# A change to a kernel

A Trainium2 kernel in raw Bass. Each change is traced through the code before it is run; then its result is given, and at the end why.

## The inputs

From the reference program:

~~~python
D_MODEL = 1024
BATCH = 1
SEQ = 1024
DEPTH = 1
CHUNK = 64
EPS = 1e-6
D_MIX = D_MODEL
SB_HEADS = 8
SB_HEAD_DIM = 64
SB_WIDTH = SB_HEADS * SB_HEAD_DIM
SB_QBLOCK = 128
GDN_HEADS = 4
GDN_HEAD_DIM = 128
GDN_WIDTH = GDN_HEADS * GDN_HEAD_DIM
CONV_WIDTH = 4
SB_QKV_COLS = 3 * SB_WIDTH
GDN_QKV_COLS = 3 * GDN_WIDTH
GDN_GATE_COLS = GDN_WIDTH
IN_COLS = SB_QKV_COLS + GDN_QKV_COLS + GDN_GATE_COLS + 2 * GDN_HEADS
PEER_HEADS = 8
N_KEYS = 128
N_EXPERTS = N_KEYS * N_KEYS
PEER_TOPK = 16
PEER_QDIM = 256
PEER_HALF = PEER_QDIM // 2
PEER_TOKEN_BLOCK = 128
kernel_name = "hybrid_sbattn_gdn_peer_layer"
_drawn_inputs = setup_inputs
def setup_inputs(seed: int = 0) -> dict:
    key = jax.random.key(seed)
    ks = jax.random.split(key, 18)
    f32 = jnp.float32
    nrm = lambda k, shape, sc: jax.random.normal(k, shape, f32) * sc
    dt = jnp.exp(jax.random.uniform(ks[8], (DEPTH, GDN_HEADS), f32, np.log(1e-3), np.log(1e-1)))
    return {
        "x": jax.random.normal(ks[0], (BATCH, SEQ, D_MODEL), f32),
        "norm1_w": 1.0 + nrm(ks[1], (DEPTH, D_MODEL), 0.02),
        "w_in": nrm(ks[2], (DEPTH, D_MODEL, IN_COLS), D_MODEL ** -0.5),
        "sb_q_norm_w": 1.0 + nrm(ks[3], (DEPTH, SB_HEAD_DIM), 0.02),
        "sb_k_norm_w": 1.0 + nrm(ks[4], (DEPTH, SB_HEAD_DIM), 0.02),
        "sb_out_norm_w": 1.0 + nrm(ks[5], (DEPTH, SB_WIDTH), 0.02),
        "gdn_conv_w": nrm(ks[6], (DEPTH, CONV_WIDTH, GDN_QKV_COLS), CONV_WIDTH ** -0.5),
        "gdn_a_log": jnp.log(jax.random.uniform(ks[7], (DEPTH, GDN_HEADS), f32, 1.0, 16.0)),
        "gdn_dt_bias": dt + jnp.log(-jnp.expm1(-dt)),
        "gdn_out_norm_w": 1.0 + nrm(ks[9], (DEPTH, GDN_HEAD_DIM), 0.02),
        "w_out": nrm(ks[10], (DEPTH, D_MIX, D_MODEL), D_MIX ** -0.5),
        "norm2_w": 1.0 + nrm(ks[11], (DEPTH, D_MODEL), 0.02),
        "peer_w_q": nrm(ks[12], (DEPTH, D_MODEL, PEER_HEADS * PEER_QDIM), D_MODEL ** -0.5),
        "peer_sub_keys_1": nrm(ks[13], (DEPTH, PEER_HEADS, N_KEYS, PEER_HALF), PEER_HALF ** -0.5),
        "peer_sub_keys_2": nrm(ks[14], (DEPTH, PEER_HEADS, N_KEYS, PEER_HALF), PEER_HALF ** -0.5),
        "peer_u": nrm(ks[15], (DEPTH, N_EXPERTS, D_MODEL), D_MODEL ** -0.5),
        "peer_v": nrm(ks[16], (DEPTH, N_EXPERTS, D_MODEL), PEER_TOPK ** -0.5),
    }
def setup_inputs(seed=0):
    import zlib
    import numpy as np
    out = dict(_drawn_inputs(seed))
    spreads = {}
    factors = {'sb_q_norm_w': 5.4,
     'sb_k_norm_w': 6.286,
     'sb_out_norm_w': 10.346,
     'gdn_out_norm_w': 15.937,
     'norm2_w': 13.164}
    for name, (base, spread) in spreads.items():
        noise = np.random.default_rng([zlib.crc32(name.encode()), seed]).standard_normal(out[name].shape)
        drawn = base * np.exp(spread * noise) if base else spread * noise
        out[name] = __import__('jax').numpy.asarray(drawn.astype(out[name].dtype))
    for name, factor in factors.items():
        out[name] = (out[name] * factor).astype(out[name].dtype)
    return out
~~~

## The kernel

This version passes the check below. Parts that the changes do not touch are left out, as marked.

~~~python
import math
from contextlib import ExitStack
import concourse.bass as bass
from concourse import mybir
F32 = mybir.dt.float32
BF16 = mybir.dt.bfloat16
U32 = mybir.dt.uint32
ALU = mybir.AluOpType
ACT = mybir.ActivationFunctionType
AX = mybir.AxisListType
P = 128
S, D = 1024, 1024
NB = S // P
# ... lines 14 to 17 left out
SBW, GW = SBH * SBD, GH * GD
COL_SV = 2 * SBW
COL_G = 3 * SBW
COL_GATE = COL_G + 3 * GW
# ... lines 22 to 27 stand in the diff
BIG = 3e38
GELU_C = 0.044715
GELU_S = math.sqrt(2.0 / math.pi)
SEG = 2
ST = SEG * P
NSEG = NB // SEG
PAIR_COLS = {"g": COL_G, "v": COL_G + 8 * P, "s": 0, "a": COL_SV, "z": COL_GATE}
PAIRS = [("g", 0), ("s", 0), ("v", 0), ("g", 1), ("s", 1), ("a", 0), ("g", 2), ("s", 2), ("v", 1), ("g", 3), ("s", 3),
         ("a", 1), ("z", 0), ("z", 1)]
NP = len(PAIRS)
CH = [(kind, 2 * c + j) for kind, c in PAIRS for j in range(2)]
NCH = len(CH)
PW = 2
PW_FIRST = 4
RU, RV, RC = 5, 4, 6
def number(kinds, n):
    return sum(CH[m][0] in kinds for m in range(n + 1))
# ... lines 45 to 50 left out
def needs_tokens(n):
    return CH[n][0] == "v" or (CH[n][0] == "g" and CH[n][1] >= GH)
def stored(n):
    return CH[n][0] != "v"
def token_count(n):
    return sum(needs_tokens(m) for m in range(n + 1))
def stores_before(n, slot):
    return sum(stored(m) for m in range(slot, n, 4))
NORMS, CONVS, SILUS, TOKS = norm_count(NCH - 1), conv_count(NCH - 1), silu_count(NCH - 1), token_count(NCH - 1)
def v_slot(m):
    tail = m - SLOTS * (NB - 1)
    return m % RV if tail < 0 else tail % (RU + RV)
def v_filled(m):
    tail = m - SLOTS * (NB - 1)
# ... lines 65 to 67 left out
    return tail // (RU + RV) + 1 + (SLOTS * (NB - 1) // RV if slot < RV else 0)
def u_filled(k):
    return len(range(k, SLOTS * NB, RU))
def steps_before(b):
    return b * (b + 1) // 2
def loads_before(b, slot):
    return sum(len(range(slot, m + 1, 2)) for m in range(b))
# ... lines 75 to 125 stand in the diff
    x_blk = x[0].rearrange("(n p) d -> n p d", p=P)
    out_blk = out[0].rearrange("(n p) d -> n p d", p=P)
    u_rows, v_rows = peer_u[0], peer_v[0]
    def scratch(name, shape):
        return nc.dram_tensor(name, shape, F32, kind="Internal").ap()
    d_w = scratch("d_w", (NP, P, KC * 256))
    d_qT = scratch("d_qT", (NB, P, 4, P))
    d_kT = scratch("d_kT", (NB, P, 4, P))
    d_v = scratch("d_v", (NB, P, SBW))
    d_gqT = scratch("d_gqT", (NB, P, GH, P))
    d_gkT = scratch("d_gkT", (NB, P, GH, P))
    d_gk = scratch("d_gk", (NB, P, GH, P))
    d_gv = scratch("d_gv", (NB, P, GH, P))
    d_gate = scratch("d_gate", (NB, P, GW))
    d_ab = scratch("d_ab", (NB, P, 2 * GH))
    d_subT = scratch("d_subT", (P, 2 * PH, NK))
    d_h = scratch("d_h", (NB, P, D))
    ctx = ExitStack()
    with ctx:
        def sb(name, shape, dt=F32):
            return ctx.enter_context(nc.sbuf_tensor(name, shape, dt))
        def sem(name):
            return ctx.enter_context(nc.semaphore(name))
# ... lines 149 to 157 left out
        iota16 = sb("iota16", [P, TOPK])
# ... lines 159 to 175 left out
        gates = [sb(f"gates{p}", [P, SLOTS]) for p in range(2)]
# ... lines 177 to 182 left out
        zz = ctx.enter_context(nc.psum_tensor("zz", [P, 2 * HALF], F32))
        rr = ctx.enter_context(nc.psum_tensor("rr", [P, 2 * HALF], F32))
        ox = ctx.enter_context(nc.psum_tensor("ox", [P, 2 * HALF], F32))
        va = ctx.enter_context(nc.psum_tensor("va", [P, 2 * HALF], F32))
        def bank(t, n):
            return t[:, n * HALF:(n + 1) * HALF]
        def heads(ap, h):
            return ap.rearrange("p (h c) -> p h c", h=h)
# ... lines 191 to 221 left out
        def T(n, m=1):
            return work[:, n * 512:(n + m) * 512]
        gqT, gkT, gk, gv, gate = (T(n) for n in range(5))
        subT = heads(T(0, 4), 2 * PH)
        qT, kT_t, v_t = T(5), [T(6), T(22)], [T(7), T(23)]
        x_in = T(5, 2)
        W = 8
        t_xt, t_p = T(W), T(W + 1)
        t_x = [t_xt, T(21)]
        t_dt, t_at, t_qd, t_vb, t_kbg, t_kd = (T(W + n) for n in range(2, 8))
        t_T, t_TT, t_u, t_wT, t_vn = (T(W + n) for n in range(8, 13))
        att_l, att_sp, att_u = [T(W), T(W + 3)], [T(W + 1), T(W + 4)], [T(W + 2), T(W + 5)]
        sq_att, sq_gdn = T(W + 6), T(W + 7)
        mixT = T(W, 2)
        h_sb = T(W + 2, 2)
        sq_h = T(W + 4, 2)
        hnT = T(W + 6, 2)
# ... lines 239 to 246 stand in the diff
        top_i = small[:, 256:512].bitcast(U32).rearrange("p (h c k) -> p h c k", h=PH, c=2)
        top_f = small[:, 512:768].rearrange("p (h c k) -> p h c k", h=PH, c=2)
# ... lines 249 to 255 stand in the diff
        e2 = small[:, 1408:1536].rearrange("p (h k) -> p h k", h=PH)
        g_sel = sm[:, 0:8]
        ex_in = sm[:, 8:24]
        ex = sm[:, 24:40]
# ... lines 260 to 263 left out
        gsum = sm[:, 160:168]
# ... lines 265 to 278 left out
        turned, turned_copied = sem("turned"), sem("turned_copied")
# ... lines 280 to 285 left out
        g_split, g_summed, ex_ready, ex_done = sem("g_split"), sem("g_summed"), sem("ex_ready"), sem("ex_done")
# ... lines 287 to 312 left out
        h_done, h_stored, h_squared, h_meaned, h_seeded = (sem("h_done"), sem("h_stored"), sem("h_squared"),
                                                           sem("h_meaned"), sem("h_seeded"))
        hn_done, hn_turned, hnT_act, hnT_dve = sem("hn_done"), sem("hn_turned"), sem("hnT_act"), sem("hnT_dve")
        pq_done, pq_copied, sub_in_b = sem("pq_done"), sem("pq_copied"), sem("sub_in_b")
        sc_done, sc_copied = sem("sc_done"), sem("sc_copied")
        best_shifted, best_exp = sem("best_shifted"), sem("best_exp")
# ... lines 319 to 324 left out
        h_back, y_done, y_stored = sem("h_back"), sem("y_done"), sem("y_stored")
# ... lines 326 to 339 left out
        def slot_of(g, j):
            if g == 0:
                return j % PW_FIRST, j // PW_FIRST
            first = len(range(j % PW, NP, PW_FIRST))
# ... lines 344 to 347 left out
        def _(sp):
# ... lines 349 to 370 left out
            def projection(g):
                b0 = SEG * g
                ahead = PW_FIRST if g == 0 else PW
                for n in range(NCH + 7):
                    m = n - 7
                    if m >= 0 and needs_tokens(m):
                        t = token_count(m) - 1
                        dst = d_gv if CH[m][0] == "v" else d_gk
                        sp.wait_ge(turned_copied, TOKS * g + t + 1)
# ... lines 380 to 387 left out
                    if 0 <= m < NCH and stored(m):
                        kind, c = CH[m]
# ... lines 390 to 394 left out
                        else:
                            dst = d_v if kind == "a" else d_gate
# ... lines 397 to 401 left out
            def projection_stored(g):
                for n in range(4):
                    sp.wait_ge(o_stored[n], 16 * stores_before(NCH, n) * (g + 1))
                for n in range(2):
                    sp.wait_ge(tok_stored[n], 16 * (TOKS // 2) * (g + 1))
                sp.wait_ge(ab_stored, 16 * SEG * (g + 1))
            def key_loads(b, j):
                t = steps_before(b) + j
                if j >= 2:
                    sp.wait_ge(z_done[0], t - 1)
# ... lines 412 to 417 stand in the diff
                    sp.wait_ge(pv_done[1], t - 1)
                sp.dma_start(v_t[j % 2], d_v[b - j]).then_inc(vj_landed[j % 2], 16)
            def mix_loads(b):
                if b:
                    sp.wait_ge(mix_done, b)
                    sp.wait_ge(sc_done, 4 * b)
                for dst, src in ((ab_in[:, :], d_ab), (gkT, d_gkT), (gqT, d_gqT), (gk, d_gk), (gv, d_gv)):
                    s2 = src[b] if len(src.shape) == 3 else src[b].rearrange("p h c -> p (h c)")
# ... lines 426 to 431 left out
            def mix_tail(b):
# ... lines 433 to 435 left out
                sp.dma_start(norm2b, norm2_w[0:1, :].to_broadcast([P, D])).then_inc(n2_landed, 16)
# ... lines 437 to 440 left out
                sp.dma_start(T(0, 4), d_subT.rearrange("p h k -> p (h k)")).then_inc(sub_in_b, 16)
                sp.wait_ge(h_done, b + 1)
                sp.dma_start(d_h[b], h_sb).then_inc(h_stored, 16)
# ... lines 444 to 452 left out
            for n, keys in enumerate((peer_sub_keys_1, peer_sub_keys_2)):
                sp.dma_start(heads(sub_in[n], PH), keys[0].rearrange("h k d -> k h d")).then_inc(sub_landed, 16)
# ... lines 455 to 460 left out
            for n in range(2):
                sp.wait_ge(sub_copied, n + 1)
                sp.dma_start(d_subT.rearrange("p (h c) k -> p h c k", c=2)[:, :, n, :],
                             heads(sub_out[n], PH)).then_inc(sub_stored, 16)
# ... lines 465 to 485 left out
            sp.wait_ge(y_stored, 64 * NB)
        @block.gpsimd
        def _(pool):
# ... lines 489 to 538 left out
            def gather_v(n):
                b, s = divmod(n, SLOTS)
                if s == 0:
                    pool.wait_ge(idxT_ready, b + 1)
                slot, times = v_slot(n), v_filled(n)
                if slot >= RV and times == 1:
                    pool.wait_ge(dotted, SLOTS * NB)
                elif b == NB - 1 and s >= RU + RV:
                    pool.wait_ge(v_used, n - RU - RV + 1)
                elif n >= RV:
                    pool.wait_ge(v_used, n - RV + 1)
                t = 32 * (s % 4) + s // 4
                g.indirect_dma_start(v_row(n), None, v_rows,
                                     bass.IndirectOffsetOnAxis(idxT[b % 3][:, t:t + 1], 0)).then_inc(
                                         v_landed[slot] if slot < RV else u_landed[slot - RV], 16)
# ... lines 554 to 564 stand in the diff
            act.preload_act_table_set("natural_log_exp_and_others")
            columns, here = [0], [-1]
            def point(*name):
                here[0] += 1
                i = here[0]
                assert POINTS[i] == name, (POINTS[i], name)
                if i in GELU:
                    act.wait_ge(gelu_arg, GELU[i] + 1)
                    a.activation(gelu_t[:, :], gelu_t[:, :], ACT.Exp, scale=-2.0 * GELU_S).then_inc(gelu_exp, 1)
                if i in TURN:
                    act.wait_ge(w_turned, TURN[i] + 1)
# ... lines 576 to 582 stand in the diff
                    h_reload(DONE[i - 3] + 1)
            def quarter_rows(rows, q):
                return rows.rearrange("(k j) (q c) -> q j k c", k=4, q=4)[q]
            def by_quarter(buf, q):
                return buf[32 * q:32 * q + 32, :].rearrange("j (k c) -> j k c", k=4)
            def h_reload(n):
                if n:
                    act.wait_ge(y_stored, 64 * n)
                act.wait_ge(h_stored, 16 * (n + 1))
# ... lines 592 to 597 left out
            def columns_to(n):
                while columns[0] < n:
                    m = columns[0]
                    columns[0] += 1
                    b, s = divmod(m, SLOTS)
                    if s == 0:
                        act.wait_ge(w_copied, b + 1)
                    if m >= RC:
                        act.wait_ge(v_used, m - RC + 1)
                    k, g = s % 4, s // 4
                    a.activation(column[:, m % RC, :], onehot[:, 31 - g:63 - g], ACT.Copy,
                                 scale=wT[b % 2][:, 32 * k + g:32 * k + g + 1]).then_inc(column_done, 1)
# ... lines 610 to 613 left out
            def projection(g):
# ... lines 615 to 620 left out
                a.activation(y8[:, 0:1], ss8[:, 0:1], ACT.Copy).then_inc(x_squared, 1)
# ... lines 622 to 634 left out
                for n in range(NCH + 9):
                    if n < NCH:
                        act.wait_ge(projected, NCH * g + n + 1)
                        if CH[n][0] in "saz":
                            if n >= 7:
                                act.wait_ge(normed, NCH * g + n - 6)
                            a.activation(s_ring[n % 7], mm_bank[n % 2], ACT.Copy).then_inc(evacuated, 1)
                        else:
# ... lines 643 to 645 left out
                            a.activation(cb[c % 2][:, 3:3 + ST], mm_bank[n % 2], ACT.Copy).then_inc(evacuated, 1)
# ... lines 647 to 685 left out
                    if 0 <= m < NCH and needs_tokens(m):
                        t = token_count(m) - 1
                        act.wait_ge(turned, TOKS * g + t + 1)
                        if t >= 2:
                            act.wait_ge(tok_stored[t % 2], 16 * ((TOKS // 2) * g + t // 2))
                        a.activation(tok_ring[t % 2], tr_bank, ACT.Copy).then_inc(turned_copied, 1)
# ... lines 692 to 700 left out
                for n in range(2):
                    act.wait_ge(tok_stored[n], 16 * (TOKS // 2) * (g + 1))
                act.wait_ge(ab_stored, 16 * SEG * (g + 1))
            def mixing(b):
                t0 = steps_before(b)
                def at(name, k):
                    if b:
                        point(name, b, k)
# ... lines 709 to 712 left out
                a.activation(t_qd, bank(zz, 0), ACT.Exp).then_inc(qd_exp, 1)
# ... lines 714 to 717 left out
                a.activation(t_T, bank(ox, 1), ACT.Copy).then_inc(tt_copied, 1)
                at("start", 2)
                for lv in range(1, 6):
                    act.wait_ge(p_done, 5 * b + lv)
                    a.activation(t_p, bank(zz, 0), ACT.Copy).then_inc(p_copied, 1)
# ... lines 723 to 725 left out
                a.activation(t_wT, bank(ox, 1), ACT.Copy).then_inc(uw_copied, 1)
# ... lines 727 to 729 left out
                if b >= 2:
                    act.wait_ge(dotted, SLOTS * (b - 1))
                a.activation(hn_t[b % 2][:, 512:1024], bank(ox, 0), ACT.Copy).then_inc(og_copied, 1)
# ... lines 733 to 749 left out
                at("mix", 0)
# ... lines 751 to 753 left out
                a.activation(mixT[:, 0:512], bank(rr, 0), ACT.Copy).then_inc(mixT_act, 1)
# ... lines 755 to 758 left out
                act.drain()
                a.activation(yh, ssh, ACT.Copy).then_inc(h_squared, 1)
                act.wait_ge(h_meaned, b + 1)
                seed(yh, msh, h_seeded)
# ... lines 763 to 781 stand in the diff
                if b >= 3:
# ... lines 783 to 789 stand in the diff
                a.activation(sub_out[n], (rr, zz)[n][:, :], ACT.Copy).then_inc(sub_copied, 1)
            for b in range(NB):
                if segment_before(b) is not None:
                    projection(segment_before(b))
                mixing(b)
            for n in range(len(POINTS)):
                if POINTS[n][0] == "last":
                    point(*POINTS[n])
            y_store(NB - 1)
        @block.vector
        def _(dve):
            v = nc.vector
            used, here = [0], [-1]
            def point(*name):
                here[0] += 1
                i = here[0]
                assert POINTS[i] == name, (POINTS[i], name)
# ... lines 807 to 815 stand in the diff
                if i + 1 in GELU:
                    b = SLOTS * (GELU[i + 1] + 1)
                dots_to(a + int(share * (b - a)))
            def spread(ap, h, n):
                return ap.unsqueeze(2).to_broadcast([P, h, n])
            def every(ap, h):
                return ap.unsqueeze(1).to_broadcast([P, h, ap.shape[1]])
            def newton(r, y, ms, a):
# ... lines 824 to 827 left out
                v.scalar_tensor_tensor(r, a, -3.0, y, ALU.add, ALU.mult)
                dve.drain()
            def one_over_one_plus(e):
                v.tensor_scalar(e, e, 1.0, BIG, ALU.add, ALU.min)
# ... lines 832 to 834 left out
            def dots_to(n):
                while used[0] < n:
                    m = used[0]
                    used[0] += 1
                    b, s = divmod(m, SLOTS)
                    dve.wait_ge(u_landed[m % RU], 16 * (m // RU + 1))
                    v.scalar_tensor_tensor(u_ring[:, m % RU, :], u_ring[:, m % RU, :], 1.0, hn_t[b % 2][:, :], ALU.mult, ALU.mult,
                                           accum_out=dots[:, s:s + 1]).then_inc(dotted, 1)
            def projection(g):
                dve.wait_ge(x_squared, g + 1)
                v.tensor_scalar(ms8, ss8, 1.0 / D, EPS, ALU.mult, ALU.add).then_inc(x_meaned, 1)
# ... lines 846 to 857 left out
                for n in range(SEG):
                    dve.wait_ge(x_turned, SEG * g + n + 1)
                    v.tensor_tensor(xT[:, 4:8, n * P:(n + 1) * P], heads(bank(rr if n else zz, 1), 4),
                                    spread(n1w[:, 4:8], 4, P), ALU.mult).then_inc(xT_dve, 1)
                for n in range(NCH + 9):
# ... lines 863 to 876 left out
                    if 0 <= m < NCH and CH[m][0] in "gvz":
                        c = silu_count(m) - 1
                        dve.wait_ge(silu_log, SILUS * g + c + 1)
                        v.scalar_tensor_tensor(e_ring[c % 2], s_ring[m % 7], 0.0, e_ring[c % 2], ALU.min,
                                               ALU.subtract).then_inc(silu_arg, 1)
# ... lines 882 to 887 left out
                    if 0 <= m < NCH:
                        kind, ck = CH[m]
# ... lines 890 to 906 left out
                        if m >= 4 and needs_tokens(m - 4):
                            dve.wait_ge(turned, TOKS * g + token_count(m - 4))
# ... lines 909 to 932 left out
                dve.wait_ge(turned_copied, TOKS * (g + 1))
                for n in range(2):
                    dve.wait_ge(tok_stored[n], 16 * (TOKS // 2) * (g + 1))
                dve.wait_ge(ab_stored, 16 * SEG * (g + 1))
            def mixing(b):
                t0 = steps_before(b)
                beta = ab_in[:, GH:2 * GH]
                mix = hn_t[b % 2][:, :]
                def at(name, k):
                    if b:
                        point(name, b, k)
                def midway(share):
                    if b:
                        between(share)
                dve.wait_ge(gdn_landed, 96 * (b + 1))
                v.tensor_copy(g_sel[0:64, 0:4], ab_in[0:64, 0:4])
                v.tensor_copy(g_sel[64:128, 4:8], ab_in[64:128, 0:4]).then_inc(g_split, 1)
# ... lines 950 to 957 left out
                v.tensor_tensor(ex_in[64:128, 4:8], ex_in[64:128, 12:16], ex_in[64:128, 0:4], ALU.subtract).then_inc(ex_ready, 1)
                v.tensor_tensor(heads(t_xt, 4), every(ident[:, :], 4), spread(ex_in[:, 0:4], 4, P), ALU.mult)
                v.tensor_tensor(heads(t_p, 4), every(ident[:, :], 4), spread(beta, 4, P), ALU.mult).then_inc(diags_ready, 1)
# ... lines 961 to 984 left out
                v.tensor_tensor(heads(t_TT, 4), every(ident[:, :], 4), heads(t_xt, 4), ALU.subtract).then_inc(tt_first, 1)
                def level(lv):
                    v.tensor_tensor(heads(t_x[lv % 2], 4), heads(t_at, 4), every(levels[:, lv, :], 4), ALU.mult).then_inc(x_ready, 1)
                level(1)
                at("start", 2)
                for lv in range(1, 6):
                    if lv < 5:
                        if lv > 1:
                            dve.wait_ge(corr_done, 5 * b + lv - 1)
# ... lines 994 to 996 left out
                        dve.wait_ge(t_corr_done, 4 * b + lv)
                        v.tensor_tensor(t_T, t_T, bank(zz, 1), ALU.subtract).then_inc(t_ready, 1)
                    dve.wait_ge(corr_done, 5 * b + lv)
                    v.tensor_tensor(t_TT, t_TT, bank(rr, 0), ALU.subtract).then_inc(tt_ready, 1)
                    at("level", lv - 1)
                dve.wait_ge(uw_copied, b + 1)
                for c in range(2):
                    r = slice(64 * c, 64 * c + 64)
                    dve.wait_ge(ws_done, 2 * b + c + 1)
                    v.tensor_tensor(t_vn[r, :], t_u[r, :], bank(zz, 0)[r, :], ALU.subtract).then_inc(vn_ready, 1)
# ... lines 1007 to 1014 left out
                for j in range(b + 1):
                    t, first = t0 + j, j == 0
                    for hg in range(2):
# ... lines 1018 to 1027 left out
                        v.scalar_tensor_tensor(att_u[hg], bank(zz, hg), 0.0, att_l[hg], ALU.min,
                                               ALU.subtract).then_inc(z_used[hg], 1)
# ... lines 1030 to 1051 left out
                v.tensor_scalar(ms12[:, 8:12], ss12[:, 8:12], 1.0 / GD, EPS, ALU.mult, ALU.add).then_inc(o_meaned, 1)
# ... lines 1053 to 1059 left out
                v.tensor_tensor(mix[:, 512:1024], mix[:, 512:1024], gate, ALU.mult).then_inc(mix_done, 1)
                dve.wait_ge(mix_turned, b + 1)
                v.tensor_copy(mixT[:, 512:1024], bank(rr, 1)).then_inc(mixT_dve, 1)
# ... lines 1063 to 1066 left out
                v.tensor_tensor(h_sb, zz[:, :], x_in, ALU.add).then_inc(h_done, 1)
                dve.wait_ge(h_squared, b + 1)
                v.tensor_scalar(msh, ssh, 1.0 / D, EPS, ALU.mult, ALU.add).then_inc(h_meaned, 1)
                dve.wait_ge(h_seeded, b + 1)
                newton(rh, yh, msh, ah)
                v.tensor_scalar(rh, rh, -0.5, None, ALU.mult)
                dve.drain()
                dve.wait_ge(n2_landed, 16 * (b + 1))
                v.scalar_tensor_tensor(mix, h_sb, rh, norm2b, ALU.mult, ALU.mult).then_inc(hn_done, 1)
# ... lines 1076 to 1084 stand in the diff
                    for h, c in four:
                        v.max(top_v[:, h, c, 0:8], sc[:, h, c, :])
                    dve.drain()
                    for h, c in four:
                        v.max_index(top_i[:, h, c, 0:8], top_v[:, h, c, 0:8], sc[:, h, c, :])
                    dve.drain()
                    midway(0.5)
                    for h, c in four:
                        v.match_replace(sc[:, h, c, :], top_v[:, h, c, 0:8], sc[:, h, c, :], -BIG)
                    dve.drain()
                    for h, c in four:
                        v.max(top_v[:, h, c, 8:16], sc[:, h, c, :])
# ... lines 1097 to 1109 stand in the diff
                        v.max(best[:, h, 0:8], flat[:, h, :])
                    dve.drain()
                    for h in hs:
                        v.max_index(ci[:, h, 0:8], best[:, h, 0:8], flat[:, h, :])
                    dve.drain()
                    midway(0.5)
                    for h in hs:
                        v.match_replace(flat[:, h, :], best[:, h, 0:8], flat[:, h, :], -BIG)
                    dve.drain()
                    for h in hs:
                        v.max(best[:, h, 8:16], flat[:, h, :])
# ... lines 1121 to 1159 stand in the diff
                dve.drain()
                v.tensor_scalar(gelu_t[:, :], gelu_t[:, :], GELU_C, 1.0, ALU.mult, ALU.add)
                dve.drain()
                v.tensor_tensor(gelu_t[:, :], gelu_t[:, :], dots[:, :], ALU.mult)
# ... lines 1164 to 1171 left out
                v.tensor_tensor(act_w[:, :], gelu_t[:, :], gates[b % 2][:, :], ALU.mult).then_inc(act_done, 1)
            def add_rows(b):
                dve.wait_ge(h_back, 64 * (b + 1))
                dve.wait_ge(v_used, SLOTS * (b + 1))
                v.tensor_tensor(y_buf[:, :], va[:, :], y_buf[:, :], ALU.add).then_inc(y_done, 1)
# ... lines 1177 to 1180 left out
            for b in range(NB):
                if segment_before(b) is not None:
                    projection(segment_before(b))
                mixing(b)
            for n in range(len(POINTS)):
                if POINTS[n][0] == "last":
                    point(*POINTS[n])
        @block.tensor
        def _(pe):
            t_ = nc.tensor
            summed_v, here, unread = [0], [-1], []
            def point(*name):
                here[0] += 1
                i = here[0]
                assert POINTS[i] == name, (POINTS[i], name)
# ... lines 1196 to 1201 stand in the diff
                a, b = V_ROWS[here[0]] if here[0] >= 0 else 0, V_ROWS[here[0] + 1]
                rows_to(a + int(share * (b - a)))
            def weights_read():
                while unread:
                    pe.wait_ge(w_copied, unread.pop() + 1)
            def mm(out_, lhsT, rhs, start=True, stop=True):
                return t_.matmul(out_, lhsT, rhs, start=start, stop=stop, skip_group_check=True)
# ... lines 1209 to 1212 left out
            def rows_to(n):
                while summed_v[0] < n:
                    m = summed_v[0]
                    summed_v[0] += 1
                    b, s = divmod(m, SLOTS)
# ... lines 1218 to 1235 left out
            def projection(g):
                for n in range(SEG):
                    pe.wait_ge(x_scaled, SEG * g + n + 1)
                    turn((rr if n else zz)[:, :], x_seg[:, n, :], KC).then_inc(x_turned, 1)
                pe.wait_ge(xT_act, SEG * (g + 1))
                pe.wait_ge(xT_dve, SEG * (g + 1))
                for n in range(NCH + 9):
                    if n < NCH:
                        kind, c = CH[n]
# ... lines 1245 to 1256 left out
                    if 0 <= m < NCH and CH[m][0] in "gs":
# ... lines 1258 to 1261 left out
                        mm(ss_bank[c % 3], (ones if CH[m][0] == "g" else mean64)[:, :], sq_ring[c % 2]).then_inc(summed, 1)
                    m = n - 7
                    if 0 <= m < NCH and needs_tokens(m):
# ... lines 1265 to 1267 left out
                        if t:
                            pe.wait_ge(turned_copied, TOKS * g + t)
# ... lines 1270 to 1280 left out
                pe.wait_ge(turned_copied, TOKS * (g + 1))
                pe.wait_ge(ab_sum, g + 1)
                pe.wait_ge(ab_exp, g + 1)
            def mixing(b):
                t0 = steps_before(b)
                def at(name, k):
                    if b:
                        point(name, b, k)
                def midway(share):
                    if b:
                        between(share)
                weights_read()
                pe.wait_ge(g_split, b + 1)
                mm(bank(ox, 1)[:, 0:4], upto[:, :], ab_in[:, 0:4])
                mm(bank(ox, 1)[:, 4:12], ones[:, :], g_sel).then_inc(g_summed, 1)
# ... lines 1296 to 1298 left out
                mm(bank(zz, 1), ones[:, :], t_p).then_inc(spread_done, 1)
                four(bank(rr, 0), gkT, gkT)
                four(bank(rr, 1), gkT, gqT).then_inc(pairs_done, 1)
# ... lines 1302 to 1305 left out
                for lv in range(1, 6):
                    pe.wait_ge(x_ready, 5 * b + lv)
                    if lv == 1:
                        pe.wait_ge(tt_copied, b + 1)
                    else:
                        pe.wait_ge(t_ready, 4 * b + lv - 1)
                    four(bank(zz, 0), t_x[lv % 2], t_T).then_inc(p_done, 1)
                    midway(0.5)
                    pe.wait_ge(p_copied, 5 * b + lv)
                    if lv > 1:
                        pe.wait_ge(tt_ready, 5 * b + lv - 1)
                    if lv < 5:
                        four(bank(zz, 1), t_TT, t_p).then_inc(t_corr_done, 1)
                    four(bank(rr, 0), t_p, t_TT).then_inc(corr_done, 1)
# ... lines 1320 to 1358 left out
                for j in range(b + 1):
                    t, first = t0 + j, j == 0
                    for hg in range(2):
                        pe.wait_ge(sp_done[hg], t + 1)
                        mm(bank(rr, hg), later[:, :], att_sp[hg], first, True).then_inc(later_done[hg], 1)
# ... lines 1364 to 1366 left out
                    for hg in range(2):
                        pe.wait_ge(arg_done[hg], t + 1)
                        mm(bank(rr, hg), rest[:, :], att_sp[hg], False, True).then_inc(rest_done[hg], 1)
# ... lines 1370 to 1380 left out
                turn(rr[:, :], hn_t[b % 2], KC).then_inc(mix_turned, 1)
# ... lines 1382 to 1386 left out
                for n in range(2):
                    for k in range(KC):
                        last = mm(bank(zz, n), mixT[:, k * P:(k + 1) * P], w_out_sb[:, k, n * HALF:(n + 1) * HALF],
# ... lines 1390 to 1392 left out
                    at("out", n)
                pe.wait_ge(hn_done, b + 1)
                turn(rr[:, :], hn_t[b % 2], KC).then_inc(hn_turned, 1)
                at("hn", 0)
# ... lines 1397 to 1403 stand in the diff
                            last = mm(heads(bank(pair[q // 2], q % 2), 4)[:, c, :], w_q_sb[:, k, col:col + P],
                                      hnT[:, k * P:(k + 1) * P], k == 0, k == KC - 1)
                        if c == 1:
# ... lines 1407 to 1420 stand in the diff
                turn(bank(zz, 1), idx_f, 1).then_inc(idx_turned, 1)
                pe.wait_ge(idxT_ready, b + 1)
            pe.wait_ge(consts, 4)
# ... lines 1424 to 1427 left out
            for n in range(2):
                turn((rr, zz)[n][:, :], sub_in[n], PH).then_inc(sub_turned, 1)
            pe.wait_ge(sub_copied, 2)
            for b in range(NB):
                if segment_before(b) is not None:
                    projection(segment_before(b))
                mixing(b)
            for n in range(len(POINTS)):
                if POINTS[n][0] == "last":
# ... lines 1437 to 1440 left out
def kernel(**inputs):
# ... lines 1442 to 1446 left out
    for name in _INS:
        a = np.ascontiguousarray(inputs[name])
        arrays[f"in_{name}"] = a
        args.append(nc.dram_tensor(f"in_{name}", a.shape, mybir.dt.from_np(a.dtype), kind="ExternalInput").ap())
    out = nc.dram_tensor("out_y", (1, S, D), F32, kind="ExternalOutput").ap()
# ... lines 1452 to 1454 left out
~~~

## The check

Each version is built for the chip and then run in the instruction-level simulator with its race detector on. The run must end, and the outputs must be finite and agree with the reference within bounds. A version can fail by a data race, a semaphore race, a deadlock, NaN or inf, wrong values, a read of memory that it has not written, or a refusal by the build. The simulator fills memory that was never written with NaN and refuses most reads of bytes that still belong to an earlier tile.

## Change 1, to the kernel above

~~~diff
--- before.py
+++ after.py
@@ -22,6 +22,7 @@
 COL_AB = COL_GATE + GW
 PH, NK, TOPK = 8, 128, 16
 SLOTS = PH * TOPK
+NCAND = 4 * TOPK + (TOPK - 4) * 4
 EPS = 1e-6
 HALF = 512
 NEG = -1e30
@@ -75,51 +76,76 @@
 def segment_before(b):
     return b // SEG if b >= 2 and b % SEG == 0 else None
 def token_turn_pending(n):
-    return any(0 <= m < NCH and needs_tokens(m) for m in (n - 7,))
+    return any(0 <= m < NCH and needs_tokens(m) for m in (n - 7, n - 8))
+STAGES = (("start", 0, 1.0, 2.0, 0), ("start", 1, 4.0, 5.0, 0), ("start", 2, 3.0, 1.5, 0), ("level", 4, 1.5, 1.5, 0),
+          ("level", 4, 3.5, 1.5, 0), ("state", 0, 1.5, 1.5, None), ("state", 1, 3.0, 1.5, None), ("key", None, 4.0, 2.0, 1),
+          ("mix", 0, 1.0, 8.0, 1), ("out", 0, 6.0, 1.5, 1), ("out", 1, 5.0, 6.0, 1), ("hn", 0, 2.0, 1.5, 1),
+          ("pq", 0, 6.0, 1.5, 1), ("pq", 1, 6.0, 1.5, 1), ("pq", 2, 3.0, 1.5, 1), ("pq", 3, 3.0, 1.5, 1),
+          ("score", 0, 1.0, 4.0, 1), ("top", 0, 1.0, 5.0, 1), ("top", 1, 1.0, 5.0, 1), ("top", 2, 1.0, 5.0, 1),
+          ("top", 3, 1.0, 5.0, 1), ("top", 4, 1.0, 5.0, 1))
+STEP_U = {"g": 1.2, "s": 2.6, "v": 1.8, "a": 3.2, "z": 2.9}
 def points():
     for b in range(1, NB):
         if segment_before(b) is not None:
             for n in range(NCH + 9):
-                yield ("p", segment_before(b), n), 5.0 if n < NCH else 1.5, None if token_turn_pending(n) else 1
-        for name, count, weight, free in (("start", 3, 6.0, 0), ("level", 5, 6.0, 0), ("state", 2, 7.0, None),
-                                          ("key", b + 1, 9.0, 1), ("mix", 1, 8.0, 1), ("out", 2, 10.0, 1), ("hn", 1, 8.0, 1),
-                                          ("pq", 4, 9.0, 1), ("score", 1, 6.0, 1), ("top", 8, 6.0, 1)):
-            for k in range(count):
-                yield (name, b, k), weight, free
-LEAD = 8
-FIRST, LAST = 100, SLOTS * (NB - 1) - 8
+                yield (("p", segment_before(b), n), *((STEP_U[CH[n][0]], 1.9) if n < NCH else (0.7, 1.0)),
+                       None if token_turn_pending(n) else 1)
+        for name, k, u, v, free in STAGES:
+            if name == "key":
+                for j in range(b + 1):
+                    yield (name, b, j), u, v, free
+            elif (name, k) == ("level", 4) and u == 1.5:
+                for lv in range(4):
+                    yield (name, b, lv), u, v, free
+            else:
+                yield (name, b, k), u, v, free
+U_FIRST, U_LAST, V_END = 100, SLOTS * (NB - 1) - 8, SLOTS * (NB - 2) - 4
 def table():
-    names, rows, free = [], [], []
-    at, ends = 0.0, {0: 0.0}
-    for name, weight, bank in points():
-        at += weight
+    names, u, v, free = [], [], [], []
+    for name, du, dv, bank in points():
         names.append(name)
-        rows.append(at)
+        u.append((u[-1] if u else 0) + du)
+        v.append((v[-1] if v else 0) + dv)
         free.append(bank)
-        if name[0] == "top" and name[2] == 7:
-            ends[name[1]] = at
-    for i, x in enumerate(rows):
-        if x <= ends[1]:
-            t = FIRST * x / ends[1]
-        else:
-            t = FIRST + (LAST - FIRST) * (x - ends[1]) / (ends[NB - 1] - ends[1])
-        rows[i] = min(int(t), SLOTS * next(b for b in ends if x <= ends[b]))
-    k = 0
-    while rows[-1] < SLOTS * (NB + 1) + LEAD:
-        rows.append(rows[-1] + 2)
-        names.append(("last", k))
-        free.append(1)
-        k += 1
-    u = [min(t, SLOTS * NB) for t in rows]
-    gelu = {next(i for i, t in enumerate(u) if t >= SLOTS * (b + 1)): b for b in range(NB)}
-    turns, of = {}, {}
+    ends = [i for i, name in enumerate(names) if name[0] == "top" and name[2] == 4]
+    first, last = u[ends[0]], u[ends[-1]]
+    at_u = []
+    for i, x in enumerate(u):
+        t = U_FIRST * x / first if i <= ends[0] else U_FIRST + (U_LAST - U_FIRST) * (x - first) / (last - first)
+        at_u.append(min(round(t), SLOTS * (1 + sum(e < i for e in ends))))
+    while at_u[-1] < SLOTS * NB:
+        at_u.append(at_u[-1] + 2)
+    n_last = len(at_u) - len(u)
+    at_u += [SLOTS * NB] * (SLOTS + n_last)
+    names += [("last", k) for k in range(len(at_u) - len(u))]
+    free += [1] * (len(at_u) - len(u))
+    gelu = {next(i for i, t in enumerate(at_u) if t >= SLOTS * (b + 1)): b for b in range(NB)}
+    turns = {}
     for i, b in gelu.items():
-        j = next(j for j in range(i + 1, len(u)) if free[j] is not None)
-        turns[j] = b
-    v = [max(0, min(t - SLOTS - LEAD, SLOTS * sum(j < i for j in turns))) for i, t in enumerate(rows)]
-    done = {next(i for i, n in enumerate(v) if n >= SLOTS * (b + 1)): b for b in range(NB)}
-    return names, u, v, gelu, turns, done, free
+        turns[next(j for j in range(i + 1, len(at_u)) if free[j] is not None)] = b
+    start = v[min(turns)]
+    at_v = []
+    for i in range(len(at_u)):
+        t = V_END * (v[i] - start) / (v[-1] - start) if i < len(v) else at_v[-1] + 2
+        at_v.append(max(0, min(round(t), SLOTS * sum(j < i for j in turns))))
+    done = {next(i for i, n in enumerate(at_v) if n >= SLOTS * (b + 1)): b for b in range(NB)}
+    cut = next(i for i, n in enumerate(at_v) if n == SLOTS * NB) + 1
+    return names[:cut], at_u[:cut], at_v[:cut], gelu, turns, done, free[:cut]
 POINTS, U_ROWS, V_ROWS, GELU, TURN, DONE, FREE = table()
+def issue_order():
+    u = v = 0
+    for i in range(len(POINTS)):
+        u0, v0, u1, v1 = u, v, U_ROWS[i], V_ROWS[i]
+        while u < u1 or v < v1:
+            if v == v1 or (u < u1 and (u - u0) * (v1 - v0) <= (v - v0) * (u1 - u0)):
+                yield "u", u
+                u += 1
+            else:
+                yield "v", v
+                v += 1
+ORDER = list(issue_order())
+def u_before(m):
+    return sum(kind == "u" for kind, n in ORDER[:ORDER.index(("v", m))])
 def hybrid_layer_kernel(nc, x, norm1_w, w_in, sb_q_norm_w, sb_k_norm_w, sb_out_norm_w, gdn_conv_w,
                         gdn_a_log, gdn_dt_bias, gdn_out_norm_w, w_out, norm2_w, peer_w_q,
                         peer_sub_keys_1, peer_sub_keys_2, peer_u, peer_v, out):
@@ -239,8 +265,10 @@
         norm2b = T(W + 8, 2)
         pqT = heads(T(W + 8, 4), 2 * PH)
         sc = T(W, 4).rearrange("p (h c k) -> p h c k", h=PH, c=2)
-        cand = T(W + 4, 4).rearrange("p (h i j) -> p h i j", h=PH, i=TOPK)
-        hot = T(W + 8, 4).rearrange("p (h k j) -> p h k j", h=PH, k=TOPK)
+        flat = T(W + 4, 2)[:, 0:PH * NCAND].rearrange("p (h n) -> p h n", h=PH)
+        cand_a = flat[:, :, 0:64].rearrange("p h (i j) -> p h i j", i=4)
+        cand_b = flat[:, :, 64:NCAND].rearrange("p h (i j) -> p h i j", i=12)
+        hot = T(W + 8, 4).rearrange("p (j h k) -> p j h k", h=PH, k=TOPK)
         state = state_t[:, :]
         small = T(21, 3)
         top_v = small[:, 0:256].rearrange("p (h c k) -> p h c k", h=PH, c=2)
@@ -249,7 +277,8 @@
         best = small[:, 768:896].rearrange("p (h k) -> p h k", h=PH)
         ci_flat = small[:, 896:1024].bitcast(U32)
         ci = ci_flat.rearrange("p (h k) -> p h k", h=PH)
-        ci_hi = small[:, 1024:1152].bitcast(U32)
+        ci_hi, ci_q = small[:, 1024:1152].bitcast(U32), T(W + 4, 2)[:, 896:1024].bitcast(U32)
+        at_f, i_f = small[:, 256:384], small[:, 384:512]
         idx_f = small[:, 1152:1280]
         ci_f = idx_f.rearrange("p (h k) -> p h k", h=PH)
         e1 = small[:, 1280:1408].rearrange("p (h k) -> p h k", h=PH)
@@ -412,6 +441,7 @@
                     sp.wait_ge(z_done[1], t - 1)
                 elif j == 1:
                     sp.wait_ge(idx_turned, b)
+                    sp.wait_ge(g_split, b + 1)
                 sp.dma_start(kT_t[j % 2], d_kT[b - j].rearrange("p h c -> p (h c)")).then_inc(k_landed[j % 2], 16)
                 if j >= 2:
                     sp.wait_ge(pv_done[0], t - 1)
@@ -554,11 +584,11 @@
             pool.wait_ge(sub_stored, 32)
             for n in range(PW, PW_FIRST):
                 pool.wait_ge(w_saved[n], 16 * len(range(n, NP, PW_FIRST)))
-            for n in range(SLOTS * (NB + 1) + LEAD):
-                if n < SLOTS * NB:
+            for kind, n in ORDER:
+                if kind == "u":
                     gather_u(n)
-                if n >= SLOTS + LEAD:
-                    gather_v(n - SLOTS - LEAD)
+                else:
+                    gather_v(n)
         @block.scalar
         def _(act):
             a = nc.scalar
@@ -576,7 +606,8 @@
                     a.activation(wT[TURN[i] % 2][:, :], bank(ox, FREE[i])[:, 0:P], ACT.Copy).then_inc(w_copied, 1)
                     if TURN[i] == 0:
                         h_reload(0)
-                columns_to(V_ROWS[min(i + 1, len(POINTS) - 1)])
+                columns_to(V_ROWS[i])
+                columns_to(min(V_ROWS[min(i + 1, len(POINTS) - 1)], V_ROWS[i] + RC))
                 if i - 1 in DONE:
                     y_store(DONE[i - 1])
                 if i - 3 in DONE and DONE[i - 3] + 1 < NB:
@@ -763,19 +794,23 @@
                 at("hn", 0)
                 act.wait_ge(hn_turned, b + 1)
                 a.activation(hnT[:, 0:512], bank(rr, 0), ACT.Copy).then_inc(hnT_act, 1)
+                act.wait_ge(h_stored, 16 * (b + 1))
+                def scores_of(q):
+                    act.wait_ge(sc_done, 4 * b + q + 1)
+                    a.activation(sc[:, 2 * q:2 * q + 2, :, :],
+                                 bank(zz if q < 2 else rr, q % 2).rearrange("p (h c k) -> p h c k", h=2, c=2),
+                                 ACT.Copy).then_inc(sc_copied, 1)
                 for q in range(4):
+                    if q >= 2:
+                        scores_of(q - 2)
                     act.wait_ge(pq_done, 4 * b + q + 1)
                     a.activation(pqT[:, 4 * q:4 * q + 4, :], heads(bank(zz if q < 2 else rr, q % 2), 4),
                                  ACT.Copy).then_inc(pq_copied, 1)
                     at("pq", q)
+                scores_of(2)
+                scores_of(3)
                 at("score", 0)
-                act.wait_ge(h_stored, 16 * (b + 1))
                 for q in range(4):
-                    act.wait_ge(sc_done, 4 * b + q + 1)
-                    a.activation(sc[:, 2 * q:2 * q + 2, :, :],
-                                 bank(zz if q < 2 else rr, q % 2).rearrange("p (h c k) -> p h c k", h=2, c=2),
-                                 ACT.Copy).then_inc(sc_copied, 1)
-                for q in range(7):
                     at("top", q)
                 act.wait_ge(best_shifted, b + 1)
                 a.activation(best, best, ACT.Exp).then_inc(best_exp, 1)
@@ -783,7 +818,7 @@
                     act.wait_ge(v_used, SLOTS * (b - 2))
                 act.wait_ge(idx_turned, b + 1)
                 a.activation(idxT[b % 3][:, :], bank(zz, 1)[:, 0:P], ACT.Copy).then_inc(idxT_ready, 1)
-                at("top", 7)
+                at("top", 4)
             projection(0)
             for n in range(2):
                 act.wait_ge(sub_turned, n + 1)
@@ -807,9 +842,11 @@
                 if i in GELU:
                     dots_to(SLOTS * (GELU[i] + 1))
                     weights(GELU[i])
+                if i in DONE:
+                    if DONE[i] + 1 < NB:
+                        dots_to(min(u_before(SLOTS * (DONE[i] + 1)), U_ROWS[i]))
+                    add_rows(DONE[i])
                 dots_to(U_ROWS[i])
-                if i in DONE:
-                    add_rows(DONE[i])
             def between(share):
                 i = here[0]
                 a, b = U_ROWS[i] if i >= 0 else 0, U_ROWS[i + 1]
@@ -1076,9 +1113,8 @@
                 at("hn", 0)
                 dve.wait_ge(hn_turned, b + 1)
                 v.tensor_copy(hnT[:, 512:1024], bank(rr, 1)).then_inc(hnT_dve, 1)
-                for q in range(4):
-                    at("pq", q)
-                at("score", 0)
+                at("pq", 0)
+                at("pq", 1)
                 for q in range(4):
                     four = [(h, c) for h in (2 * q, 2 * q + 1) for c in range(2)]
                     dve.wait_ge(sc_copied, 4 * b + q + 1)
@@ -1097,13 +1133,19 @@
                     dve.drain()
                     for h, c in four:
                         v.max_index(top_i[:, h, c, 8:16], top_v[:, h, c, 8:16], sc[:, h, c, :])
-                    at("top", q)
-                dve.drain()
-                v.tensor_tensor(cand, top_v[:, :, 0, :].unsqueeze(3).to_broadcast([P, PH, TOPK, TOPK]),
-                                top_v[:, :, 1, :].unsqueeze(2).to_broadcast([P, PH, TOPK, TOPK]), ALU.add)
+                    if q < 2:
+                        at("pq", 2 + q)
+                    elif q == 2:
+                        at("score", 0)
+                    else:
+                        at("top", 0)
+                dve.drain()
+                for part, ranks, n in ((cand_a, slice(0, 4), TOPK), (cand_b, slice(4, TOPK), 4)):
+                    shape = [P, PH, part.shape[2], n]
+                    v.tensor_tensor(part, top_v[:, :, 0, ranks].unsqueeze(3).to_broadcast(shape),
+                                    top_v[:, :, 1, 0:n].unsqueeze(2).to_broadcast(shape), ALU.add)
                 v.tensor_copy(top_f, top_i)
                 dve.drain()
-                flat = T(W + 4, 4).rearrange("p (h n) -> p h n", h=PH)
                 for q in range(2):
                     hs = range(4 * q, 4 * q + 4)
                     for h in hs:
@@ -1121,39 +1163,45 @@
                     dve.drain()
                     for h in hs:
                         v.max_index(ci[:, h, 8:16], best[:, h, 8:16], flat[:, h, :])
-                    at("top", 4 + q)
+                    at("top", 1 + q)
                 dve.drain()
                 v.tensor_copy(gsum, best[:, :, 0])
                 v.tensor_scalar(ci_hi, ci_flat, 4, None, ALU.logical_shift_right)
+                v.tensor_scalar(ci_q, ci_flat, 2, None, ALU.logical_shift_right)
+                v.tensor_copy(at_f, ci_flat)
                 dve.drain()
                 v.tensor_tensor(best, best, spread(gsum, PH, TOPK), ALU.subtract).then_inc(best_shifted, 1)
-                for table, which, e in ((0, ci_hi, e1), (1, ci_flat, e2)):
-                    if table:
-                        dve.drain()
-                        v.tensor_scalar(ci_flat, ci_flat, TOPK - 1, None, ALU.bitwise_and)
-                        dve.drain()
-                    v.tensor_copy(ci_f, which.rearrange("p (h k) -> p h k", h=PH))
+                v.tensor_copy(idx_f, ci_hi)
+                v.tensor_copy(i_f, ci_q)
+                dve.drain()
+                v.scalar_tensor_tensor(i_f, i_f, -12.0, idx_f, ALU.add, ALU.max)
+                dve.drain()
+                def ranked(rank, c, e):
+                    for n in range(TOPK):
+                        v.scalar_tensor_tensor(hot[:, n, :, :], heads(rank, PH), float(n),
+                                               top_f[:, :, c, n:n + 1].to_broadcast([P, PH, TOPK]), ALU.is_equal, ALU.mult)
                     dve.drain()
-                    v.tensor_tensor(hot, ci_f.unsqueeze(3).to_broadcast([P, PH, TOPK, TOPK]),
-                                    iota16[:, :].unsqueeze(1).unsqueeze(1).to_broadcast([P, PH, TOPK, TOPK]), ALU.is_equal)
-                    dve.drain()
-                    v.tensor_tensor(hot, hot, top_f[:, :, table, :].unsqueeze(2).to_broadcast([P, PH, TOPK, TOPK]), ALU.mult)
-                    dve.drain()
-                    v.tensor_reduce(e, hot, AX.X, ALU.add)
-                    if table == 0:
-                        at("top", 6)
-                    else:
-                        midway(0.8)
-                dve.wait_ge(best_exp, b + 1)
-                v.tensor_reduce(gsum, best, AX.X, ALU.add)
-                dve.drain()
-                v.reciprocal(gsum, gsum)
-                dve.drain()
-                v.tensor_tensor(gates[b % 2][:, :].rearrange("p (h k) -> p h k", h=PH), best, spread(gsum, PH, TOPK), ALU.mult)
+                    v.tensor_reduce(e, hot.rearrange("p j h k -> p h k j"), AX.X, ALU.add)
+                v.tensor_scalar(idx_f, i_f, 4.0, 48.0, ALU.mult, ALU.add)
+                dve.drain()
+                v.scalar_tensor_tensor(idx_f, i_f, 16.0, idx_f, ALU.mult, ALU.min)
+                dve.drain()
+                v.tensor_tensor(at_f, at_f, idx_f, ALU.subtract)
+                ranked(i_f, 0, e1)
+                at("top", 3)
+                dve.drain()
+                ranked(at_f, 1, e2)
+                dve.drain()
                 v.scalar_tensor_tensor(idx[b % 2][:, :].rearrange("p (h k) -> p h k", h=PH), e1, float(NK), e2,
                                        ALU.mult, ALU.add)
                 v.scalar_tensor_tensor(ci_f, e1, float(NK), e2, ALU.mult, ALU.add).then_inc(idx_ready, 1)
-                at("top", 7)
+                dve.wait_ge(best_exp, b + 1)
+                v.tensor_reduce(gsum, best, AX.X, ALU.add)
+                dve.drain()
+                v.reciprocal(gsum, gsum)
+                dve.drain()
+                v.tensor_tensor(gates[b % 2][:, :].rearrange("p (h k) -> p h k", h=PH), best, spread(gsum, PH, TOPK), ALU.mult)
+                at("top", 4)
             def weights(b):
                 dve.drain()
                 v.tensor_tensor(gelu_t[:, :], dots[:, :], dots[:, :], ALU.mult)
@@ -1196,6 +1244,8 @@
                 rows_to(V_ROWS[i])
                 if i in TURN:
                     pe.wait_ge(act_done, TURN[i] + 1)
+                    if name[0] == "p":
+                        pe.wait_ge(turned_copied, TOKS * name[1] + token_count(min(name[2] - 7, NCH - 1)))
                     turn(bank(ox, FREE[i]), act_w, 1).then_inc(w_turned, 1)
                     unread.append(TURN[i])
             def between(share):
@@ -1397,7 +1447,16 @@
                 pe.wait_ge(hnT_act, b + 1)
                 pe.wait_ge(hnT_dve, b + 1)
                 pair = (zz, rr)
+                def scores_of(q):
+                    pe.wait_ge(pq_copied, 4 * b + q + 1)
+                    for c in range(4):
+                        last = mm(heads(bank(pair[q // 2], q % 2), 4)[:, c, :], pqT[:, 4 * q + c, :], subT[:, 4 * q + c, :])
+                    last.then_inc(sc_done, 1)
                 for q in range(4):
+                    if q == 2:
+                        pe.wait_ge(sub_in_b, 16 * (b + 1))
+                    if q >= 2:
+                        scores_of(q - 2)
                     for c in range(4):
                         col = (4 * q + c) * P
                         for k in range(KC):
@@ -1407,14 +1466,10 @@
                             midway(0.5)
                     last.then_inc(pq_done, 1)
                     at("pq", q)
-                pe.wait_ge(sub_in_b, 16 * (b + 1))
-                for q in range(4):
-                    pe.wait_ge(pq_copied, 4 * b + q + 1)
-                    for c in range(4):
-                        last = mm(heads(bank(pair[q // 2], q % 2), 4)[:, c, :], pqT[:, 4 * q + c, :], subT[:, 4 * q + c, :])
-                    last.then_inc(sc_done, 1)
+                scores_of(2)
+                scores_of(3)
                 at("score", 0)
-                for q in range(8):
+                for q in range(5):
                     at("top", q)
                 pe.wait_ge(sc_copied, 4 * b + 4)
                 pe.wait_ge(idx_ready, b + 1)
~~~

### Trace

1. Hunks in order.
 - `NCAND = 64 + 48 = 112`.
 - `STAGES`, `points`, `table`, `issue_order`, `u_before`: new U/V schedule; "top" has 5 points instead of 8.
 - Views: `flat` in T12–T13 (896 of 1024 columns), `cand_a`, `cand_b`, `hot` as `(j h k)` in T16–T19, `ci_q` in the last 128 columns of T13, `at_f`/`i_f` over `top_i`.
 - SP: extra `g_split` wait in `key_loads`, j == 1.
 - Pool: gathers follow `ORDER`.
 - ScalarE: `columns_to` limited to RC ahead; scores interleaved with pq.
 - VectorE: `add_rows` moved before the main `dots_to`; reduced candidates; new decode; `idx_ready` before the gates.
 - TensorE: `turned_copied` wait before a turn in a projection; scores interleaved; 5 top points.

2. Does the decode return the right pair? Sums (i+1)(j+1) ≤ 16 are kept: for i ≥ 4, j ≤ 2, and `cand_b` has 4 columns. For c < 64, c>>4 is i, and (c>>2)−12 does not exceed it (c = 63: 3 and 3; c = 48: 0 and 3). For c = 64: 4 and 4; c = 80: 8 beats 5; c = 111: 15 beats 6. The base is `min(16i, 4i+48)`, equal at i = 4, so j = c − base is 0..15 or 0..3. The decode is right at both ends.

3. Shapes and overlap. PH*NCAND = 896, and `ci_q` takes 896:1024, so they touch without overlap. `hot` is 16*8*16 = 2048 columns, four T blocks. `hot[:, n]` is [P,8,16], as are `heads(rank, PH)` and the broadcast `top_f`. The reduction reads `p h k j`, j innermost, into e. `at_f` and `i_f` lie in T21 over `top_i`; `v.tensor_copy(top_f, top_i)` and several drains precede their first write.

4. Drains. The Trainium skill (VectorE page) warns that issue order alone does not protect a read after a write. `i_f`, `idx_f` and `ci_q` each have a `dve.drain()` between write and read. `at_f` is subtracted before `ranked(i_f,...)`, whose inner drain precedes its read. `hot` is rewritten only after the drain following `at("top", 3)`. `e2` is drained before `idx`. Nothing is open here.

5. Scores early: PSUM. TensorE order is pq0→zz0, pq1→zz1, scores0→zz0, pq2→rr0, scores1→zz1, pq3→rr1, scores2→rr0, scores3→rr1. Each score waits `pq_copied, 4b+q+1`; ScalarE copies scores q−2 before pq q, the same sequence. `sub_in_b` precedes the first score. rr is written after `hnT_act` and `hnT_dve`. No bank is overwritten while it is unread.

6. Scores early: SBUF. sc q=0..3 are T8..T11, over mixT (T8–T9) and `h_sb` (T10–T11). ScalarE has passed `pq_done`, later in TensorE order than the mixT matmuls, and `hn_turned`, after VectorE read `h_sb`. The moved `h_stored` wait covers the DMA that reads `h_sb`; that store waits only on `h_done` in its printed lines. hnT is T14–T15, outside `flat`. VectorE writes `hot` over pqT only after the fourth `sc_copied`, so its readers have finished.

7. `idx_ready` now precedes the reads of `best` (T22). Can key_loads(b,1) overwrite T22 through `kT_t[1]`? `idx_turned` alone would no longer cover the gates. The new `sp.wait_ge(g_split, b + 1)` does: its increment is on a VectorE copy at the start of mixing(b), behind the gates instruction in VectorE's FIFO. `v_t[1]` (T23) follows on SP. `g_split` itself needs `mix_loads(b)`; the SP main loop is left out, as are the projection buffers' addresses and load waits.

8. Schedule, u. Block weights from 2 on are 140.3, 76, 148.3, 84, 156.3, 92, total 696.9, or 1.131 rows a unit. Ends are 100, 256 (capped), 345, 512, 607, 768 (capped), 888. ScalarE's wait `dotted, SLOTS*(b-1)` needs 128 in block 2, 256 in block 3 and 768 in block 7, all reached in time. `idx[b%2]` and `gates[b%2]` are rewritten after their older rows are dotted and weighed.

9. Schedule, v. Turn 0 is at p14, so V runs over about 650 units to 764, 1.175 a unit. Turn 1 is at ("top",2,3), V = 124, then 130. Turn 2 is at p17 of block 4, turn 3 at ("start",5,0) with V held at 384, turn 4 at p15 of block 6 held at 512. After the holds V jumps 256→265, 384→399 and 512→527. Row s == 0 always waits `w_copied`.

10. Hang at ("top",4)? TensorE passes it before `idx_turned`, while ScalarE waits `idx_turned` before it. TensorE needs columns up to V[top4]; ScalarE has made min(V[top4], V[top3]+6). The step is 5×1.175 = 5.9, rounded 5 or 6. In block 2, 124→130 needs columns 124..129; column 129 waits `v_used` 124, met by TensorE at top3. Six is exactly enough, so this loop closes.

11. Hang at `DONE`? In block 2 V reaches 130 at top4, so row 128 presumably needs `add_rows(0)` (TensorE's wait there is left out). VectorE first dots `u_before(128)` rows, which the Pool queue puts ahead of v row 128, then waits `v_used` 128. The last block skips the lookup of row 1024, which does not exist.

12. `gather_v`'s tail waits `dotted, SLOTS*NB`. Rows from 896 are capped until turn 7, whose point follows U = 1024, so every u gather is already issued on Pool. No hang there.

13. `GELU` points: could ScalarE wait for `gelu_arg` while VectorE needs u rows behind v rows lacking columns? At ("top",4,4) and p14 of block 6 V is flat at its cap; at the others the step is a few rows, below RC plus the RV slots. The jump 384→399 would matter for a TensorE `midway` between start 0 and start 1; those lines are left out, and no such call is printed.

14. Turn in a projection. FREE is 1 (ox bank 1). At p14 `token_count(7)` is 2, at p17 `token_count(10)` is 2, at p15 `token_count(8)` is 2: chunks 4 and 5 only. They were turned at n = 11 and 12, so the `turned_copied` wait can be met and orders the bank against ScalarE's copy. The next token turn is n = 19.

15. Weighing. The riskiest new access is the late read of `best` against the T22 load; `sp.wait_ge(g_split, b + 1)` closes it. The tightest wait is top4, with six columns for six rows. Remaining doubt lies in the unprinted projection loads and start-stage midways, where a race or hang is possible but not shown. The forecast is a pass.

Verdict before the run: it passes the check (chance of passing: 69 in 100).

### Result

The version passed the check. It also gave the right result on a Trainium2 chip.

## Why change 1 passed

A near version failed with a data race:

~~~text
RaceCondition: Single-core race (core 0)
WRITE(out_y) without proper synchronization with prior op WRITE(out_y) that updates y_stored to 464, but this WRITE only waited on y_stored >= 448. Both are SDMA packets (numbered per (queue, engine) ring, over the whole run, in the order their producers registered them): prior is packets on HWDGE queue of Activation (qActDynamicHW) engines 0,1,2,3,4,5,6,7,8,9,10,11,12,13,14,15 (#60 on engine 0); current is packets on HWDGE queue of Activation (qActDynamicHW) engines 0,1,2,3,4,5,6,7,8,9,10,11,12,13,14,15 (#64 on engine 0): same ring (engine 0), but no packet from #60 up to (not including) #64  [cut]
[cut]
~~~

From that version to this one:

~~~diff
--- before.py
+++ after.py
@@ -77,5 +77,5 @@
     return b // SEG if b >= 2 and b % SEG == 0 else None
 def token_turn_pending(n):
-    return any(0 <= m < NCH and needs_tokens(m) for m in (n - 7,))
+    return any(0 <= m < NCH and needs_tokens(m) for m in (n - 7, n - 8))
 STAGES = (("start", 0, 1.0, 2.0, 0), ("start", 1, 4.0, 5.0, 0), ("start", 2, 3.0, 1.5, 0), ("level", 4, 1.5, 1.5, 0),
           ("level", 4, 3.5, 1.5, 0), ("state", 0, 1.5, 1.5, None), ("state", 1, 3.0, 1.5, None), ("key", None, 4.0, 2.0, 1),
@@ -100,5 +100,5 @@
             else:
                 yield (name, b, k), u, v, free
-V_END = SLOTS * (NB - 2) + 12
+U_FIRST, U_LAST, V_END = 100, SLOTS * (NB - 1) - 8, SLOTS * (NB - 2) - 4
 def table():
     names, u, v, free = [], [], [], []
@@ -112,5 +112,5 @@
     at_u = []
     for i, x in enumerate(u):
-        t = SLOTS * x / first if i <= ends[0] else SLOTS + SLOTS * (NB - 2) * (x - first) / (last - first)
+        t = U_FIRST * x / first if i <= ends[0] else U_FIRST + (U_LAST - U_FIRST) * (x - first) / (last - first)
         at_u.append(min(round(t), SLOTS * (1 + sum(e < i for e in ends))))
     while at_u[-1] < SLOTS * NB:
@@ -130,5 +130,5 @@
         at_v.append(max(0, min(round(t), SLOTS * sum(j < i for j in turns))))
     done = {next(i for i, n in enumerate(at_v) if n >= SLOTS * (b + 1)): b for b in range(NB)}
-    cut = next(i for i, n in enumerate(at_v) if n == SLOTS * NB) + 4
+    cut = next(i for i, n in enumerate(at_v) if n == SLOTS * NB) + 1
     return names[:cut], at_u[:cut], at_v[:cut], gelu, turns, done, free[:cut]
 POINTS, U_ROWS, V_ROWS, GELU, TURN, DONE, FREE = table()
@@ -1245,4 +1245,6 @@
                 if i in TURN:
                     pe.wait_ge(act_done, TURN[i] + 1)
+                    if name[0] == "p":
+                        pe.wait_ge(turned_copied, TOKS * name[1] + token_count(min(name[2] - 7, NCH - 1)))
                     turn(bank(ox, FREE[i]), act_w, 1).then_inc(w_turned, 1)
                     unread.append(TURN[i])
~~~

The easiest place to break is the end of the point list. ScalarE stores a finished block one point late, `if i - 1 in DONE: y_store(DONE[i - 1])`, and after the last point calls `y_store(NB - 1)` unconditionally. Block 7 must therefore have no point behind its `DONE` point.

`done` records block 7 at the first i with V ≥ 1024. `cut` takes the first V equal to 1024, the same index, plus 1. The `DONE` point is thus the last one, and only the trailing call stores block 7.

The near version cut at `+ 4`, which left three points behind it. The first of them already stores block 7, and the trailing call stores it again. The message fits: 464 = 64·7 + 16 is the first of block 7's four stores, and the later write to `out_y` had waited only for 448 = 64·7. The rings number the two #60 and #64, four apart. The body of `y_store` is left out, so the pair is likely the first quarter of the two calls.

The kernel before the change was safe because its loop stopped at the first row reaching `SLOTS * (NB + 1) + LEAD`, where V is 1024. The rule, that two writes of the same part of an output be ordered, comes from the message; the double call comes from the code.

The trace in hindsight. The forecast was right. One step is inexact without harm: step 13 gives every other `GELU` point a step of a few rows, but V is also flat at p11 of block 2 (at 0), at p16 of block 4 (held at 256) and at ("last",3) (held at 768), which is only safer. Step 7 closes a real risk with `sp.wait_ge(g_split, b + 1)`, and steps 8 to 10 recount correctly: 696.9 units, 124 then 130, six columns for six rows. The trace never examined `cut` against `y_store(NB - 1)`, the spot where the near version broke, so its pass rests on other risks. Step 11 guesses TensorE's wait before row 128. Step 14 assumes that the token turns share ox bank 1; `tr_bank` is left out. Steps 7 and 13 leave doubts on unprinted projection loads and midways; the simulator run showed no race or hang there, and the chip run gave the right result.

To carry over. When a rebuilt schedule table drives actions delayed by a point or more and a trailing call handles the final block, check that the table's cut leaves no point on which the delayed action repeats that block.
